# Weight ring deepened from three slots to four with the low split made in place, and the streamed modulation rows moved to a four-slot ring

A Trainium2 kernel in raw Bass, reviewed for correctness before it was run.

## The reference

~~~python
import jax, jax.numpy as jnp
from jax import lax
import numpy as np
D_MODEL = 1024
BATCH = 1
SEQ = 128
DEPTH = 2
DEC_BATCH = 1
DEC_SEQ = 256
PAST_LEN = 128
GRID_W = 64
N_HEADS = 8
N_KV_HEADS = 2
HEAD_DIM = 64
GQA_GROUP = N_HEADS // N_KV_HEADS
AXIS_ROPE_DIM = HEAD_DIM // 2
ROPE_THETA = 10000.0
Q_BLOCK = 128
ATT_Q = N_HEADS * HEAD_DIM
ATT_KV = N_KV_HEADS * HEAD_DIM
CONV_CH = 512
CONV_K = 31
FOURIER_GROUPS = 4
FOURIER_GROUP_CH = 128
FOURIER_CH = FOURIER_GROUPS * FOURIER_GROUP_CH
SGU_GROUPS = 4
SGU_GROUP_CH = 128
SGU_CH = SGU_GROUPS * SGU_GROUP_CH
CHUNK = 128
FFN_DIM = 2816
N_SUBLAYERS = 3
N_MOD = 3 * N_SUBLAYERS
EVEN_IN = ATT_Q + 2 * ATT_KV + 2 * CONV_CH
EVEN_OUT = ATT_Q + CONV_CH
ODD_IN = FOURIER_CH + 2 * SGU_CH
ODD_OUT = FOURIER_CH + SGU_CH
N_EVEN = (DEPTH + 1) // 2
N_ODD = DEPTH // 2
RMS_EPS = 1e-6
LN_EPS = 1e-5
kernel_name = 'hybrid_diffusion_prefix_trunk_step'
def rms_norm(x, g):
    xf = x.astype(jnp.float32)
    y = xf * lax.rsqrt(jnp.mean(xf * xf, axis=-1, keepdims=True) + RMS_EPS)
    return (y * g.astype(jnp.float32)).astype(x.dtype)
def layer_norm(x, g, b):
    xf = x.astype(jnp.float32)
    mu = jnp.mean(xf, axis=-1, keepdims=True)
    xc = xf - mu
    var = jnp.mean(xc * xc, axis=-1, keepdims=True)
    return (xc * lax.rsqrt(var + LN_EPS) * g.astype(jnp.float32) + b.astype(jnp.float32)).astype(x.dtype)
def adaln(cond, w, b):
    return (jax.nn.silu(cond) @ w + b).reshape(cond.shape[0], N_MOD, D_MODEL)
def modulate(x, g, shift, scale):
    return rms_norm(x, g) * (1 + scale) + shift
def swiglu(h, w_in, w_out):
    gate, up = jnp.split(h @ w_in, 2, axis=-1)
    return (jax.nn.silu(gate) * up) @ w_out
def rope_tables(rows):
    t = jnp.arange(rows * GRID_W)
    row = (t // GRID_W).astype(jnp.float32)
    col = (t % GRID_W).astype(jnp.float32)
    inv_freq = 1.0 / (ROPE_THETA ** (jnp.arange(0, AXIS_ROPE_DIM, 2, dtype=jnp.float32) / AXIS_ROPE_DIM))
    ang = jnp.concatenate([row[:, None] * inv_freq, col[:, None] * inv_freq], axis=-1)
    return jnp.cos(ang), jnp.sin(ang)
def apply_rope(x, cos, sin):
    xf = x.astype(jnp.float32).reshape(*x.shape[:-1], HEAD_DIM // 2, 2)
    x0, x1 = xf[..., 0], xf[..., 1]
    cs = cos[None, :, None, :]
    sn = sin[None, :, None, :]
    out = jnp.stack([x0 * cs - x1 * sn, x0 * sn + x1 * cs], axis=-1)
    return out.reshape(x.shape).astype(x.dtype)
def block_attention(q, k, v):
    bsz, lq = q.shape[0], q.shape[1]
    nb = lq // Q_BLOCK
    qb = q.reshape(bsz, nb, Q_BLOCK, N_KV_HEADS, GQA_GROUP, HEAD_DIM).swapaxes(0, 1)
    scale = HEAD_DIM ** -0.5
    def one_block(qblk):
        s = jnp.einsum('bqkgd,bskd->bkgqs', qblk, k).astype(jnp.float32) * scale
        p = jax.nn.softmax(s, axis=-1).astype(v.dtype)
        return jnp.einsum('bkgqs,bskd->bqkgd', p, v)
    out = lax.map(one_block, qb)
    return out.swapaxes(0, 1).reshape(bsz, lq, ATT_Q)
def depthwise_conv(x, w, b):
    y = lax.conv_general_dilated(
        x, w[:, None, :], window_strides=(1,), padding=[(CONV_K // 2, CONV_K // 2)],
        dimension_numbers=('NWC', 'WIO', 'NWC'), feature_group_count=x.shape[-1])
    return y + b
def even_mixer(h, w_in, w_out, q_g, k_g, conv_w, conv_b, cn_g, cn_b, rope, ctx_kv):
    bsz, length, _ = h.shape
    q, k, v, a = jnp.split(h @ w_in, [ATT_Q, ATT_Q + ATT_KV, ATT_Q + 2 * ATT_KV], axis=-1)
    q = rms_norm(q.reshape(bsz, length, N_HEADS, HEAD_DIM), q_g)
    k = rms_norm(k.reshape(bsz, length, N_KV_HEADS, HEAD_DIM), k_g)
    v = v.reshape(bsz, length, N_KV_HEADS, HEAD_DIM)
    if ctx_kv is None:
        own_kv = (k, v)
        attn = block_attention(q, k, v)
    else:
        cos, sin = rope
        ck, cv = ctx_kv
        attn = block_attention(apply_rope(q, cos, sin),
                               jnp.concatenate([ck, apply_rope(k, cos, sin)], axis=1),
                               jnp.concatenate([cv, v], axis=1))
        own_kv = None
    glu = a[..., :CONV_CH] * jax.nn.sigmoid(a[..., CONV_CH:])
    conv = jax.nn.silu(layer_norm(depthwise_conv(glu, conv_w, conv_b), cn_g, cn_b))
    return jnp.concatenate([attn, conv], axis=-1) @ w_out, own_kv
def odd_mixer(h, w_in, w_out, sn_g, sn_b, w_s, b_s):
    bsz, length, _ = h.shape
    f, u, v = jnp.split(h @ w_in, [FOURIER_CH, FOURIER_CH + SGU_CH], axis=-1)
    f = f.reshape(bsz, length, FOURIER_GROUPS, FOURIER_GROUP_CH).astype(jnp.float32)
    four = jnp.fft.fft2(f, axes=(1, 3), norm='ortho').real.astype(h.dtype).reshape(bsz, length, FOURIER_CH)
    v = layer_norm(v, sn_g, sn_b).reshape(bsz, length // CHUNK, CHUNK, SGU_GROUPS, SGU_GROUP_CH)
    v = jnp.einsum('gpq,bnqgc->bnpgc', w_s, v) + jnp.swapaxes(b_s, 0, 1)[:, :, None]
    sgu = u * v.reshape(bsz, length, SGU_CH)
    return jnp.concatenate([four, sgu], axis=-1) @ w_out, None
def macaron_layer(x, mod, norm_g, ffn_in, ffn_out, mixer):
    m = mod[:, :, None, :]
    x = x + 0.5 * m[:, 2] * swiglu(modulate(x, norm_g[0], m[:, 0], m[:, 1]), ffn_in[0], ffn_out[0])
    mixed, own_kv = mixer(modulate(x, norm_g[1], m[:, 3], m[:, 4]))
    x = x + m[:, 5] * mixed
    x = x + 0.5 * m[:, 8] * swiglu(modulate(x, norm_g[2], m[:, 6], m[:, 7]), ffn_in[1], ffn_out[1])
    return x, own_kv
def run_stream(x, cond, rope, ctx_k, ctx_v, w_mod, b_mod, norm_g, ffn_w_in, ffn_w_out,
               ev_w_in, ev_w_out, q_norm_g, k_norm_g, conv_w, conv_b, conv_norm_g, conv_norm_b,
               od_w_in, od_w_out, sgu_norm_g, sgu_norm_b, sgu_w, sgu_b):
    ks, vs = [], []
    for layer in range(DEPTH):
        mod = adaln(cond, w_mod[layer], b_mod[layer])
        j = layer // 2
        if layer % 2 == 0:
            ctx_kv = None if ctx_k is None else (ctx_k[:, j], ctx_v[:, j])
            def mixer(h):
                return even_mixer(h, ev_w_in[j], ev_w_out[j], q_norm_g[j], k_norm_g[j], conv_w[j],
                                  conv_b[j], conv_norm_g[j], conv_norm_b[j], rope, ctx_kv)
        else:
            def mixer(h):
                return odd_mixer(h, od_w_in[j], od_w_out[j], sgu_norm_g[j], sgu_norm_b[j],
                                 sgu_w[j], sgu_b[j])
        x, own_kv = macaron_layer(x, mod, norm_g[layer], ffn_w_in[layer], ffn_w_out[layer], mixer)
        if own_kv is not None:
            ks.append(own_kv[0])
            vs.append(own_kv[1])
    return x, ks, vs
def setup_inputs(seed: int = 0) -> dict:
    key = jax.random.key(seed)
    ks = jax.random.split(key, 25)
    def nrm(k, shape, s):
        return jax.random.normal(k, shape, jnp.float32) * s
    return {
        'x_prompt': nrm(ks[0], (BATCH, SEQ, D_MODEL), 1.0),
        'x_sample': nrm(ks[1], (DEC_BATCH, DEC_SEQ, D_MODEL), 1.0),
        'cache_k': nrm(ks[2], (DEC_BATCH, N_EVEN, PAST_LEN, N_KV_HEADS, HEAD_DIM), 1.0),
        'cache_v': nrm(ks[3], (DEC_BATCH, N_EVEN, PAST_LEN, N_KV_HEADS, HEAD_DIM), 1.0),
        'c': nrm(ks[4], (DEC_BATCH, D_MODEL), 1.0),
        'c_ctx': nrm(ks[5], (D_MODEL,), 1.0),
        'w_mod': nrm(ks[6], (DEPTH, D_MODEL, N_MOD * D_MODEL), 0.3 * D_MODEL ** -0.5),
        'b_mod': nrm(ks[7], (DEPTH, N_MOD * D_MODEL), 0.01),
        'norm_g': 1.0 + nrm(ks[8], (DEPTH, N_SUBLAYERS, D_MODEL), 0.05),
        'ffn_w_in': nrm(ks[9], (DEPTH, 2, D_MODEL, 2 * FFN_DIM), D_MODEL ** -0.5),
        'ffn_w_out': nrm(ks[10], (DEPTH, 2, FFN_DIM, D_MODEL), FFN_DIM ** -0.5),
        'ev_w_in': nrm(ks[11], (N_EVEN, D_MODEL, EVEN_IN), D_MODEL ** -0.5),
        'ev_w_out': nrm(ks[12], (N_EVEN, EVEN_OUT, D_MODEL), EVEN_OUT ** -0.5),
        'q_norm_g': 1.0 + nrm(ks[13], (N_EVEN, HEAD_DIM), 0.05),
        'k_norm_g': 1.0 + nrm(ks[14], (N_EVEN, HEAD_DIM), 0.05),
        'conv_w': nrm(ks[15], (N_EVEN, CONV_K, CONV_CH), CONV_K ** -0.5),
        'conv_b': nrm(ks[16], (N_EVEN, CONV_CH), 0.01),
        'conv_norm_g': 1.0 + nrm(ks[17], (N_EVEN, CONV_CH), 0.05),
        'conv_norm_b': nrm(ks[18], (N_EVEN, CONV_CH), 0.01),
        'od_w_in': nrm(ks[19], (N_ODD, D_MODEL, ODD_IN), D_MODEL ** -0.5),
        'od_w_out': nrm(ks[20], (N_ODD, ODD_OUT, D_MODEL), ODD_OUT ** -0.5),
        'sgu_norm_g': 1.0 + nrm(ks[21], (N_ODD, SGU_CH), 0.05),
        'sgu_norm_b': nrm(ks[22], (N_ODD, SGU_CH), 0.01),
        'sgu_w': nrm(ks[23], (N_ODD, SGU_GROUPS, CHUNK, CHUNK), CHUNK ** -0.5),
        'sgu_b': 1.0 + nrm(ks[24], (N_ODD, SGU_GROUPS, CHUNK), 0.01),
    }
def reference(x_prompt, x_sample, cache_k, cache_v, c, c_ctx, w_mod, b_mod, norm_g, ffn_w_in,
              ffn_w_out, ev_w_in, ev_w_out, q_norm_g, k_norm_g, conv_w, conv_b, conv_norm_g,
              conv_norm_b, od_w_in, od_w_out, sgu_norm_g, sgu_norm_b, sgu_w, sgu_b):
    weights = (w_mod, b_mod, norm_g, ffn_w_in, ffn_w_out, ev_w_in, ev_w_out, q_norm_g, k_norm_g,
               conv_w, conv_b, conv_norm_g, conv_norm_b, od_w_in, od_w_out, sgu_norm_g,
               sgu_norm_b, sgu_w, sgu_b)
    y_prompt, ctx_ks, ctx_vs = run_stream(x_prompt, c_ctx[None, :], None, None, None, *weights)
    new_cache_k = jnp.stack(ctx_ks, axis=1)
    new_cache_v = jnp.stack(ctx_vs, axis=1)
    rows = x_sample.shape[1] // GRID_W
    rope = rope_tables(rows)
    y_sample, _, _ = run_stream(x_sample, c, rope, cache_k, cache_v, *weights)
    return (y_prompt, y_sample, new_cache_k, new_cache_v)
_drawn_inputs = setup_inputs
def setup_inputs(seed=0):
    import zlib
    import numpy as np
    out = dict(_drawn_inputs(seed))
    spreads = {}
    factors = {'cache_k': 8.0,
     'cache_v': 8.0,
     'b_mod': 3.836,
     'q_norm_g': 8.0,
     'conv_b': 8.0,
     'conv_norm_g': 8.0,
     'conv_norm_b': 8.0,
     'sgu_norm_g': 8.0,
     'sgu_norm_b': 8.0,
     'sgu_b': 8.0}
    for name, (base, spread) in spreads.items():
        noise = np.random.default_rng([zlib.crc32(name.encode()), seed]).standard_normal(out[name].shape)
        drawn = base * np.exp(spread * noise) if base else spread * noise
        out[name] = __import__('jax').numpy.asarray(drawn.astype(out[name].dtype))
    for name, factor in factors.items():
        out[name] = (out[name] * factor).astype(out[name].dtype)
    return out
~~~

## The kernel before

This version passed the check below.

Parts that the change does not touch are left out, as marked.

~~~python
from contextlib import ExitStack
import numpy as np
import concourse.bass as bass
import concourse.mybir as mybir
FP32 = mybir.dt.float32
F32R = mybir.dt.float32r
ALU = mybir.AluOpType
ACT = mybir.ActivationFunctionType
AX = mybir.AxisListType
P = 128
D_MODEL, CTX, LAT, PAST = 1024, 128, 256, 128
TOK = CTX + LAT
TT = TOK // P
SEGS = [(0, 0, CTX), (1, CTX, TOK)]
KT = D_MODEL // P
FFN = 2816
FT = FFN // P
HEADS, KV_HEADS, HD = 8, 2, 64
QT = HEADS * HD // P
GRID_W, THETA = 64, 10000.0
CONV_CH, CONV_K = 512, 31
CT = CONV_CH // P
PADW = CONV_K // 2
PAD_AT = [PADW, 2 * PADW + CTX]
PAD_N = 3 * PADW + TOK
CONV_N = PAD_N - (CONV_K - 1)
CONV_AT = [0, CTX + PADW]
N_MOD = 9
N_SUB = 6
MODT = N_MOD * KT
RMS_EPS, LN_EPS = 1e-6, 1e-5
EARLY_TAPS = 3
POOL_TILES, TAP_BUFS = [0, 3], 2
DVE_TILES = [1, 2]
RING = 3
MRING = 3
UNIT = 2048
HALF = UNIT // 2
FFN_OUT_UNITS = FT // 2
FFN_UNITS = FT + FFN_OUT_UNITS
M0_UNITS, M1_UNITS = 11, 10
_sizes = [FFN_UNITS, M0_UNITS, FFN_UNITS, FFN_UNITS, M1_UNITS, FFN_UNITS]
UNIT0 = [sum(_sizes[:i]) for i in range(6)]
UNITS = sum(_sizes)
PAIR = 2 * P
PAIR_TILES = 2
GROUPS_FIRST = 3
LOOPS = (FT - 1) // RING
FIRST_TILES = MRING * GROUPS_FIRST * PAIR_TILES
MOD_TILES = 2 * MODT - FIRST_TILES
TILES_BEFORE = {0: 3, 2: 0, 3: 0, 5: 2}
TILE_LOOPS = {0: LOOPS, 2: LOOPS, 3: LOOPS, 5: 2}
TILES_OUT = {0: [3, 3] + [2] * 8, 2: [2] + [1] * 9, 3: [3] + [2] * 8 + [0], 5: [0] * 10}
TILE0, _t = {}, 0
for _s in (0, 2, 3, 5):
    TILE0[_s] = _t
    _t += TILES_BEFORE[_s] + MRING * TILE_LOOPS[_s] + sum(TILES_OUT[_s])
assert _t == MOD_TILES and MRING == RING
LAYER_PAIRS = MODT // PAIR_TILES
FFN_OF = {0: (0, 0), 2: (0, 1), 3: (1, 0), 5: (1, 1)}
COND_ROWS = 32
COND_AT = 2 * (MRING - 1)
A_BMOD, A_NORM_G, A_ROWS = 0, MODT, MODT + N_SUB * KT
B_BMOD, B_CONV_B = 0, MODT
B_CN_G, B_CN_B, B_SN_G, B_SN_B = (B_CONV_B + CT * i for i in range(1, 5))
B_QG = B_CONV_B + 5 * CT
B_KG, B_ROWS = B_QG + 1, B_QG + 2
R_SWAP, R_COS, R_SIN, R_N = 0, P, P + LAT, P + 2 * LAT
F_CH, F_LAT, F_CTX, F_N = 0, 2 * P, 2 * P + 4 * LAT, 2 * P + 4 * LAT + 2 * P
def shape_constants():
# ... lines 71 to 78 left out
    sin = np.repeat(np.sin(ang), 2, axis=1).T * np.tile([-1.0, 1.0], half)[:, None]
    rope = np.concatenate([swap, np.tile(cos, (2, 1)), np.tile(sin, (2, 1))], axis=1)
# ... lines 81 to 88 left out
def weight_units(ffn_w_in, ffn_w_out, ev_w_in, ev_w_out, od_w_in, od_w_out):
# ... lines 90 to 112 left out
    for j, (kt0, d0) in enumerate(((0, 4), (0, 0), (4, 0), (4, 4))):
        out_block(UNIT0[4] + 6 + j, od_w_out[0], kt0, d0)
    return units.reshape(UNITS, P, UNIT)
def modulation_pairs(w_mod):
    n = MRING * GROUPS_FIRST
    w = w_mod[0, :, 0:n * PAIR].reshape(KT, P, n, PAIR).transpose(2, 1, 0, 3)
    return np.ascontiguousarray(w, dtype=np.float32).reshape(n, P, UNIT)
def modulation_rows(w_mod):
    w = w_mod.transpose(0, 2, 1).reshape(2 * MODT, P, D_MODEL)[FIRST_TILES:]
    return np.ascontiguousarray(w, dtype=np.float32)
def build(nc, x_prompt, x_sample, cache_k, cache_v, c, c_ctx, b_mod, norm_g,
          q_norm_g, k_norm_g, conv_w, conv_b, conv_norm_g, conv_norm_b,
          sgu_norm_g, sgu_norm_b, sgu_w, sgu_b, k_ident, k_rope, k_fourier, w_units, w_pairs, w_rows,
          y_prompt, y_sample, new_cache_k, new_cache_v):
    ctx = ExitStack()
    with ctx:
        def sb(name, shape, dt=FP32, stack=ctx):
            return stack.enter_context(nc.sbuf_tensor(name, shape, dt))
        def sem(name):
            return ctx.enter_context(nc.semaphore(name))
        w_raw = sb("w_raw", [P, RING, UNIT])
        w_hi = sb("w_hi", [P, RING, UNIT], F32R)
        w_lo = sb("w_lo", [P, RING, UNIT], F32R)
        m_raw = sb("m_raw", [P, MRING, UNIT])
        x = sb("x", [P, KT, TOK])
        a_hi = sb("a_hi", [P, KT, TOK], F32R)
        a_lo = sb("a_lo", [P, KT, TOK], F32R)
        ident = sb("ident", [P, P])
        ones = sb("ones", [P, P])
        ones_mean = sb("ones_mean", [P, P])
        vec_a = sb("vec_a", [P, A_ROWS])
        vec_b = sb("vec_b", [P, B_ROWS])
        conv_wt = sb("conv_wt", [P, CT, CONV_K])
        cond = sb("cond", [P, KT, COND_AT + COND_ROWS])
        mod_pick = sb("mod_pick", [P, 2 * MRING])
        mod_part = sb("mod_part", [P, PAIR])
        mod_cols = sb("mod_cols", [P, 2 * MODT, 2])
        m_shift = sb("m_shift", [P, N_SUB, KT, 2])
        m_scale = sb("m_scale", [P, N_SUB, KT, 2])
# ... lines 152 to 202 left out
        fourier = sb("fourier", [P, F_N], stack=r)
        ws_nat = sb("ws_nat", [P, CT, P], stack=r)
        ws_t = sb("ws_t", [P, CT, P], stack=r)
        bs = sb("bs", [P, CT, P], stack=r)
        r.close()
        ps = ctx.enter_context(nc.psum_tensor("ps", [P, 8, 512], FP32))
        raw_in = [sem(f"raw_in{i}") for i in range(RING)]
        hi_done = sem("hi_done")
        lo_done = sem("lo_done")
        unit_done = sem("unit_done")
        mod_in = [sem(f"mod_in{i}") for i in range(MRING)]
        mod_used = sem("mod_used")
        tile_in = [sem(f"tile_in{i}") for i in range(MRING)]
        half_used, tile_used = sem("half_used"), sem("tile_used")
        rows_in, silu_rows = sem("rows_in"), sem("silu_rows")
        part_copied = sem("part_copied")
        cols_done = sem("cols_done")
        cols_copied = sem("cols_copied")
        const_in, cond_in, x_in = sem("const_in"), sem("cond_in"), sem("x_in")
        cond_t = sem("cond_t")
        vectors_in = sem("vectors_in")
        setup = sem("setup")
        pick_ready = sem("pick_ready")
        rows_t, rows_c = sem("rows_t"), sem("rows_c")
        cond_ready = sem("cond_ready")
# ... lines 228 to 254 left out
        ln_added = sem("ln_added")
        o_in, o_copied, o_t, o_tc, o_z_done, o_z_copied, o_sgu, o_bias, o_four = (
            sem(n) for n in ("o_in", "o_copied", "o_t", "o_tc", "o_z_done", "o_z_copied", "o_sgu", "o_bias",
                             "o_four"))
        block = ctx.enter_context(nc.Block())
        def slot(u):
            return u % RING
        def probs(m):
            return e_sig if m % 2 else prob
        def conv_sum():
            return rot[:].rearrange("p a b -> p (a b)")[:, 0:CONV_N]
        def mod_rows(b):
            return m_raw[:, b, 0:D_MODEL]
        def cond_row(cnd):
            return m_raw[:, cnd, D_MODEL:UNIT]
        def row_products():
            return m_raw[:, 2, D_MODEL:UNIT]
        @block.sync
        def _(sp):
            def load_unit(u, i=0):
                sp.wait_ge(lo_done, u + 1 + RING * i)
                sp.dma_start(w_raw[:, slot(u), :].unsqueeze(1),
                             w_units[bass.ds(u + i * RING, 1)].rearrange("u p n -> p u n")).then_inc(raw_in[slot(u)], 16)
            def load_pair(group, b, i=0):
                sp.wait_ge(mod_used, MRING * group + b + 1 + MRING * i)
                sp.dma_start(m_raw[:, b, :].unsqueeze(1),
                             w_pairs[bass.ds(MRING * group + b + i * MRING, 1)].rearrange("u p n -> p u n")
                             ).then_inc(mod_in[b], 16)
            def load_tile(n, i=0):
                if n >= MRING:
                    sp.wait_ge(tile_used, n - MRING + 1 + MRING * i)
                sp.dma_start(mod_rows(n % MRING).unsqueeze(1),
                             w_rows[bass.ds(n + MRING * i, 1)].rearrange("t p n -> p t n")).then_inc(tile_in[n % MRING], 16)
            def load_ffn(s):
                u0, n = UNIT0[s], TILE0[s]
                if s == 0:
                    for pair in range(MRING, MRING * GROUPS_FIRST):
                        if pair == MRING * GROUPS_FIRST - 2:
                            load_unit(u0)
                        load_pair(pair // MRING, pair % MRING)
                else:
                    load_unit(u0)
                load_unit(u0 + 1)
                load_unit(u0 + 2)
                if s == 0:
                    sp.wait_ge(mod_used, MRING * (GROUPS_FIRST + 1))
                    for cnd, src in enumerate((c_ctx.unsqueeze(0), c)):
                        sp.dma_start(cond_row(cnd), src.to_broadcast([P, D_MODEL])).then_inc(rows_in, 16)
                for _ in range(TILES_BEFORE[s]):
                    load_tile(n)
                    n += 1
                done = 0
                for rounds, with_tiles in ((TILE_LOOPS[s], True), (LOOPS - TILE_LOOPS[s], False)):
                    if rounds:
                        with sp.Fori(0, rounds) as i:
                            for b in range(RING):
                                load_unit(u0 + 3 + RING * done + b, i)
                                if with_tiles:
                                    load_tile(n + b, i)
                        done += rounds
                n += MRING * TILE_LOOPS[s]
                for j, tiles in enumerate(TILES_OUT[s]):
                    if j < FFN_OUT_UNITS - 2:
                        load_unit(u0 + FT + 2 + j)
                    for _ in range(tiles):
                        load_tile(n)
                        n += 1
            sp.dma_start(ident[:], k_ident).then_inc(const_in, 16)
            sp.dma_start(cond_rows[0:KT, :], c_ctx.rearrange("(r n) -> r n", n=P)).then_inc(cond_in, 16)
            sp.dma_start(cond_rows[KT:2 * KT, :], c[0].rearrange("(r n) -> r n", n=P)).then_inc(cond_in, 16)
            for b in range(MRING):
                load_pair(0, b)
            sp.dma_start(x_nat[:, 0, :], x_prompt[0]).then_inc(x_in, 16)
            sp.dma_start(x_nat[:, 1:TT, :], x_sample[0].rearrange("(a p) n -> p a n", p=P)).then_inc(x_in, 16)
            load_ffn(0)
            u = UNIT0[1]
            for n in range(5):
                load_unit(u + n)
            sp.wait_ge(a_ready, 2 * KT)
            sp.wait_ge(unit_done, RING + UNIT0[1])
            for dst, src in ((rope[:], k_rope), (ck_nat[:], cache_k[0, 0].rearrange("t g d -> t (g d)")),
                             (v_nat[:, TT, :], cache_v[0, 0].rearrange("t g d -> t (g d)"))):
                sp.dma_start(dst, src).then_inc(e_in, 16)
            for n in range(5, M0_UNITS):
                load_unit(u + n)
# ... lines 340 to 342 left out
            for j in range(M1_UNITS):
                load_unit(u + j)
                if j == 3:
                    sp.wait_ge(a_ready, 5 * KT)
                    sp.wait_ge(unit_done, RING + u)
                    for dst, src in ((fourier[:], k_fourier), (ws_nat[:], sgu_w[0].rearrange("g p q -> p g q"))):
                        sp.dma_start(dst, src).then_inc(o_in, 16)
                    for g in range(CT):
                        sp.dma_start(bs[:, g, :], sgu_b[0, g:g + 1, :].to_broadcast([P, P])).then_inc(o_in, 16)
            load_ffn(5)
            for tt in range(TT):
                sp.wait_ge(out_c, tt + 1)
                dst = y_prompt[0] if tt == 0 else y_sample[0, (tt - 1) * P:tt * P, :]
                sp.dma_start(dst, x_nat[:, tt, :]).then_inc(out_done, 16)
            sp.wait_ge(out_done, 16 * TT)
            sp.wait_ge(cache_out, 32)
        @block.gpsimd
        def _(pool):
# ... lines 361 to 363 left out
            def add_squares(n):
                for d in range(1, ADDED):
# ... lines 366 to 368 left out
                    first = n_sq[:, 0, :] if d == 1 else n_acc[:]
                    nc.gpsimd.tensor_tensor(n_acc[:], first, n_sq[:, d, :], ALU.add).then_inc(acc_done, 1)
            add_squares(0)
            add_squares(1)
            pool.wait_ge(unit_done, RING + UNIT0[1])
            pool.wait_ge(a_ready, 2 * KT)
            nc.gpsimd.memset(padded[:], 0.0).then_inc(e_zero, 1)
# ... lines 376 to 411 left out
        def _(act):
# ... lines 413 to 431 left out
            def split(u, i=0):
                act.wait_ge(raw_in[slot(u)], 16 * (u // RING + 1) + 16 * i)
                act.wait_ge(unit_done, u + 1 + RING * i)
                nc.scalar.activation(w_hi[:, slot(u), :], w_raw[:, slot(u), :], ACT.Copy).then_inc(hi_done, 1)
            def preload(n, func):
                nc.scalar.activation(warm[:, n:n + 1], ones[:, 0:1], func)
# ... lines 438 to 444 left out
            def norm(n):
                for d in range(KT):
                    for cnd, lo, hi in SEGS:
                        act.wait_ge(full_done, 2 * (KT * n + d) + cnd + 1)
                        nc.scalar.activation(a_hi[:, d, lo:hi], n_full[:, d, lo:hi], ACT.Identity,
                                             bias=m_shift[:, n, d, cnd:cnd + 1]).then_inc(a_hi_done, 1)
            def ffn(s):
                u0, f = UNIT0[s], FFN_AT[s]
                def step(t, b, i):
                    split(u0 + t + 2, i)
                    act.wait_ge(unit_done, RING + u0 + t + 1 + RING * i)
                    act.wait_ge(h_ready, FT * f + t + 1 + RING * i)
                    nc.scalar.activation(glu[:, 0, :], ps[:, 2 * b, 0:TOK], ACT.Silu).then_inc(silu_done, 1)
                    act.wait_ge(prod_done, RING + FT * f + t + 1 + RING * i)
                    nc.scalar.activation(h_hi[:, bass.ds(t + RING * i, 1), :], glu[:],
                                         ACT.Copy).then_inc(h_hi_done, 1)
                step(0, 0, 0)
                with act.Fori(0, LOOPS) as i:
                    for b in range(RING):
                        step(1 + b, (1 + b) % RING, i)
                split(u0 + FT + 2)
                ahead = min(FFN_UNITS - FT - 2, UNITS - (u0 + FT + 3))
                with act.Fori(0, ahead // RING) as i:
                    for b in range(RING):
                        split(u0 + FT + 3 + b, i)
                for b in range(ahead // RING * RING, ahead):
                    split(u0 + FT + 3 + b)
                if s < 5:
                    split(u0 + FFN_UNITS + 1)
            norm_stats(0)
            for v in range(2):
                act.wait_ge(rows_t, v + 1)
# ... lines 477 to 484 left out
            for cnd in range(2):
                nc.scalar.activation(cond_row(cnd), cond_row(cnd), ACT.Silu).then_inc(silu_rows, 1)
            ffn(0)
            norm_stats(1)
            norm(1)
            u = UNIT0[1]
            def sigmoid(n, j):
                act.wait_ge(unit_done, RING + u + n + 1)
                if j >= 2:
                    act.wait_ge(glu_done, j - 1)
# ... lines 495 to 514 left out
            for n in range(2, 5):
                split(u + n + 2)
                tap_products(0, 6 * n - 8, 6 * n - 2)
                act.wait_ge(unit_done, RING + u + n + 1)
                for h in range(2):
                    m = 2 * (n - 2) + h
# ... lines 521 to 611 left out
            for j in range(6):
                split(u + j + 2)
                act.wait_ge(unit_done, RING + u + j + 1)
                for h in range(2):
                    n = 2 * j + h
# ... lines 617 to 658 left out
        def _(dve):
            self_n = [0]
            def mark(ins):
                ins.then_inc(dve_self, 1)
                self_n[0] += 1
                return self_n[0]
            def split(u, i=0):
                dve.wait_ge(hi_done, u + 1 + RING * i)
                nc.vector.tensor_tensor(w_lo[:, slot(u), :], w_raw[:, slot(u), :], w_hi[:, slot(u), :].bitcast(FP32),
                                        ALU.subtract).then_inc(lo_done, 1)
            def part_copy(g, i=0):
                dve.wait_ge(mod_used, MRING * (g + 2) + MRING * i)
                if g:
                    dve.wait_ge(cols_done, g + i)
                nc.vector.tensor_copy(mod_part[:], ps[:, 6, 0:PAIR]).then_inc(part_copied, 1)
            def cols_copy(g, i=0):
                dve.wait_ge(cols_done, g + 1 + i)
                n = MRING * PAIR_TILES
                dst = mod_cols[:, bass.ds(n * g + n * i, n), :].rearrange("p (a q) c -> p q a c", a=MRING)
                nc.vector.tensor_copy(dst, ps[:, 7, 0:2 * n].rearrange("p (q a c) -> p q a c", q=PAIR_TILES, a=MRING)
                                      ).then_inc(cols_copied, 1)
            def mod_tile(n, i=0):
                dve.wait_ge(tile_in[n % MRING], 16 * (n // MRING + 1) + 16 * i)
                if n:
                    dve.wait_ge(half_used, n + MRING * i)
                for cnd, out, done in ((0, row_products(), half_used), (1, mod_rows(n % MRING), tile_used)):
                    nc.vector.scalar_tensor_tensor(
                        out, mod_rows(n % MRING), 1.0, cond_row(cnd), ALU.mult, ALU.mult,
                        accum_out=mod_cols[:, bass.ds(FIRST_TILES + n + MRING * i, 1), cnd]).then_inc(done, 1)
            def mod_ready(tiles):
                dve.wait_ge(cols_copied, 1 + GROUPS_FIRST)
                if tiles > FIRST_TILES:
                    dve.wait_ge(tile_used, tiles - FIRST_TILES)
            def bias(s, which):
                layer, m = s // 3, 3 * (s % 3) + which
                v, base = (vec_a, A_BMOD) if layer == 0 else (vec_b, B_BMOD)
                return v[:, base + m * KT:base + (m + 1) * KT].unsqueeze(2).to_broadcast([P, KT, 2])
            def raw_mod(s, which):
                t = (s // 3) * MODT + (3 * (s % 3) + which) * KT
                return mod_cols[:, t:t + KT, :]
            def modulation_in(s):
                dve.wait_ge(rows_c, 2)
                mod_ready((3 * s + 2) * KT)
                mark(nc.vector.tensor_tensor(m_shift[:, s], raw_mod(s, 0), bias(s, 0), ALU.add))
                dve.wait_ge(dve_self, mark(nc.vector.tensor_tensor(m_scale[:, s], raw_mod(s, 1), bias(s, 1), ALU.add)))
                g = vec_a[:, A_NORM_G + s * KT:A_NORM_G + (s + 1) * KT].unsqueeze(2).to_broadcast([P, KT, 2])
                dve.wait_ge(dve_self, mark(nc.vector.scalar_tensor_tensor(
                    m_scale[:, s], m_scale[:, s], 1.0, g, ALU.add, ALU.mult)))
            def modulation_gate(s):
# ... lines 708 to 710 left out
                if s % 3 != 1:
                    dve.wait_ge(dve_self, mark(nc.vector.tensor_scalar(m_gate[:, s], m_gate[:, s], 0.5, None, ALU.mult)))
            def residual(s, d):
                for cnd, lo, hi in SEGS:
                    ins = nc.vector.scalar_tensor_tensor(x[:, d, lo:hi], ps[:, d, lo:hi], m_gate[:, s, d, cnd:cnd + 1],
                                                         x[:, d, lo:hi], ALU.mult, ALU.add)
                ins.then_inc(x_ready, 1)
            def norm_stats(n, unit=None):
                if unit is not None:
                    split(unit)
                dve.wait_ge(stat_done, n + 1)
                nc.vector.tensor_scalar(stat[:, 0:TT], ps[:, 0, 0:TT], 1.0 / D_MODEL, RMS_EPS,
                                        ALU.mult, ALU.add).then_inc(ms_done, 1)
                dve.wait_ge(root_done, n + 1)
                dve.wait_ge(dve_self, mark(nc.vector.reciprocal(stat[:, 8:8 + TT], stat[:, 4:4 + TT])))
                nc.vector.tensor_tensor(n_diag[:], ident[:].unsqueeze(1).to_broadcast([P, TT, P]),
                                        stat[:, 8:8 + TT].unsqueeze(2).to_broadcast([P, TT, P]), ALU.mult).then_inc(diag_done, 1)
            def norm(n):
                bank = BC_BANK[n]
                dve.wait_ge(bc_done, n + 1)
                for d in range(KT + 1):
                    if d < KT:
                        for cnd, lo, hi in SEGS:
                            nc.vector.scalar_tensor_tensor(n_full[:, d, lo:hi], ps[:, bank, lo:hi],
                                                           m_scale[:, n, d, cnd:cnd + 1], x[:, d, lo:hi],
                                                           ALU.mult, ALU.mult).then_inc(full_done, 1)
                    if d >= 1:
                        e = d - 1
                        for cnd, lo, hi in SEGS:
                            dve.wait_ge(a_hi_done, 2 * (KT * n + e) + cnd + 1)
                            ins = nc.vector.scalar_tensor_tensor(a_lo[:, e, lo:hi], n_full[:, e, lo:hi],
                                                                 m_shift[:, n, e, cnd:cnd + 1],
                                                                 a_hi[:, e, lo:hi].bitcast(FP32), ALU.add, ALU.subtract)
                        ins.then_inc(a_ready, 1)
            def ffn(s):
                u0, f, n = UNIT0[s], FFN_AT[s], TILE0[s]
                def step(t, b, i, tile):
                    split(u0 + t + 2, i)
                    dve.wait_ge(silu_done, FT * f + t + 1 + RING * i)
                    nc.vector.tensor_tensor(glu[:, 0, :], glu[:, 0, :], ps[:, 2 * b + 1, 0:TOK],
                                            ALU.mult).then_inc(prod_done, 1)
                    dve.wait_ge(h_hi_done, FT * f + t + 1 + RING * i)
                    nc.vector.tensor_tensor(h_lo[:, bass.ds(t + RING * i, 1), :], glu[:],
                                            h_hi[:, bass.ds(t + RING * i, 1), :].bitcast(FP32),
                                            ALU.subtract).then_inc(h_ready, 1)
                    if tile is not None:
                        mod_tile(tile, i)
                if s == 0:
                    dve.wait_ge(silu_rows, 2)
                for _ in range(TILES_BEFORE[s]):
                    mod_tile(n)
                    n += 1
                step(0, 0, 0, None)
                done = 0
                for rounds, with_tiles in ((TILE_LOOPS[s], True), (LOOPS - TILE_LOOPS[s], False)):
                    if rounds:
                        with dve.Fori(0, rounds) as i:
                            for b in range(RING):
                                step(1 + RING * done + b, (1 + b) % RING, i, n + b if with_tiles else None)
                        done += rounds
                n += MRING * TILE_LOOPS[s]
                for j, tiles in enumerate(TILES_OUT[s]):
                    if u0 + FT + 2 + j < UNITS:
                        split(u0 + FT + 2 + j)
                    for _ in range(tiles):
                        mod_tile(n)
                        n += 1
                modulation_gate(s)
                for d in range(KT):
                    if d < KT - 1:
                        dve.wait_ge(y_done, (KT - 1) * f + M_Y[s] + d + 1)
                    else:
                        dve.wait_ge(unit_done, RING + u0 + FFN_UNITS)
                    residual(s, d)
                if s < 5:
                    modulation_in(s + 1)
            dve.sem_inc(lo_done, RING)
            dve.sem_inc(part_copied, 1)
            dve.sem_inc(cols_copied, 1)
# ... lines 790 to 845 left out
            NS = 2 * TT * (QT + 1)
            dve.wait_ge(qk_stat, 1)
            nc.vector.tensor_scalar(stat[:, 0:NS], ps[:, 6, 0:NS], 1.0 / HD, RMS_EPS, ALU.mult, ALU.add).then_inc(qk_ms, 1)
            dve.wait_ge(qk_root, 1)
            dve.wait_ge(dve_self, mark(nc.vector.reciprocal(stat_row[:, 0:NS], stat_row[:, 0:NS])))
            nc.vector.tensor_copy(qk_wide[:], stat_row[:, 0:NS].unsqueeze(2).to_broadcast([P, NS, HD])).then_inc(qk_wide_done, 1)
            split(u + 7)
            taps(1, 28, CONV_K)
            glu_mul(2)
            for j in range(QT + 1):
                dve.wait_ge(qk_bc, j + 1)
                col = B_QG if j < QT else B_KG
                nc.vector.scalar_tensor_tensor(qk[:, j, :], qk[:, j, :], vec_b[:, col:col + 1], ps[:, BC_BANKS[j], 0:TOK],
                                               ALU.mult, ALU.mult).then_inc(qk_normed, 1)
            dve.wait_ge(e_in, 48)
            dve.wait_ge(qk_normed, QT + 1)
# ... lines 862 to 875 left out
            def attention(m):
# ... lines 877 to 881 left out
                dve.wait_ge(dve_self, a)
                nc.vector.tensor_scalar(smaxn[:, at], smax[:, at], -(HD ** -0.5), None, ALU.mult).then_inc(max_done, 1)
            def normalize(m):
                width = CTX if m % TT == 0 else LAT + PAST
# ... lines 886 to 923 left out
            def layer_norm_scale(m, bank, diag):
                dve.wait_ge(ln_stat, m + 1)
                nc.vector.tensor_scalar(stat[:, 0:TT], ps[:, bank, 0:TT], 1.0 / CONV_CH, LN_EPS, ALU.mult, ALU.add).then_inc(ln_ms, 1)
                dve.wait_ge(ln_root, m + 1)
                dve.wait_ge(dve_self, mark(nc.vector.reciprocal(stat[:, 8:8 + TT], stat_row[:, 0:TT])))
# ... lines 929 to 938 left out
            for j in range(CT):
                nc.vector.tensor_tensor(qk_sq[:, j, :].rearrange("p (a b) -> p a b", a=TT),
                                        qk[:, j, :].rearrange("p (a b) -> p a b", a=TT),
                                        ps[:, 4:4 + TT, TOK:], ALU.mult).then_inc(ln_y, 1)
            for j in range(CT):
                mix_low(QT + j, qk[:, j, :])
            split(u + 11)
            for d in range(KT):
                if d % 4 < 3:
                    dve.wait_ge(y_done, (KT - 1) + (d // 4) * 3 + d % 4 + 1)
                else:
                    dve.wait_ge(unit_done, RING + u + 10 + d // 4)
                residual(1, d)
            modulation_in(2)
# ... lines 953 to 970 left out
            for j in range(CT):
                nc.vector.tensor_tensor(o_sq[:, j, :], o_v[:, j, :], ps[:, 4, 0:TOK], ALU.mult).then_inc(ln_y, 1)
            split(u + 8)
            for g in range(CT):
# ... lines 975 to 981 left out
            for g in range(CT):
# ... lines 983 to 987 left out
                dve.wait_ge(o_copied, 12)
                nc.vector.tensor_tensor(o_sq[:, g, :], o_sq[:, g, :], o_u[:, g, :], ALU.mult).then_inc(o_bias, 1)
            for g in range(CT):
                dve.wait_ge(mix_hi, 2 * QT + 2 * CT + g + 1)
# ... lines 992 to 996 left out
            for d in range(KT):
                if d % 4 < 3:
                    dve.wait_ge(y_done, 3 * (KT - 1) + 6 + (d // 4) * 3 + d % 4 + 1)
                else:
                    dve.wait_ge(unit_done, RING + u + 9 + d // 4)
                residual(4, d)
            modulation_in(5)
# ... lines 1004 to 1007 left out
        def _(pe):
# ... lines 1009 to 1015 left out
            def in_unit(u, banks, i=0):
                pe.wait_ge(lo_done, RING + u + 1 + RING * i)
                for k in range(KT):
                    for h in range(2):
                        ins = three(ps[:, banks + h, 0:TOK], tile_of(w_hi, u, h * KT + k), tile_of(w_lo, u, h * KT + k),
                                    a_hi[:, k, :], a_lo[:, k, :], k == 0, k == KT - 1)
                ins.then_inc(unit_done, 1)
            def first_units(u, banks, n, together=True):
                if not together:
                    for k in range(KT):
                        pe.wait_ge(a_ready, KT * n + k + 1)
                        if k == 0:
                            pe.wait_ge(lo_done, RING + u + 1)
                        for h in range(2):
                            ins = three(ps[:, banks[0] + h, 0:TOK], tile_of(w_hi, u, h * KT + k),
                                        tile_of(w_lo, u, h * KT + k), a_hi[:, k, :], a_lo[:, k, :], k == 0, k == KT - 1)
                    ins.then_inc(unit_done, 1)
                    in_unit(u + 1, banks[1])
                    return
                for m in range(2):
                    pe.wait_ge(lo_done, RING + u + m + 1)
                for k in range(KT):
                    pe.wait_ge(a_ready, KT * n + k + 1)
                    for m in range(2):
# ... lines 1040 to 1042 left out
                        if k == KT - 1:
                            ins.then_inc(unit_done, 1)
            def mod_sums(g, b, i=0):
                pe.wait_ge(mod_in[b], 16 * (g + 1) + 16 * i)
# ... lines 1047 to 1073 left out
            def norm_spread(n):
                pe.wait_ge(diag_done, n + 1)
                spread(BC_BANK[n], n_diag).then_inc(bc_done, 1)
            def norm(n):
                norm_sums(n)
                norm_spread(n)
            def ffn(s):
                u0, f = UNIT0[s], FFN_AT[s]
                def step(t, i):
                    pe.wait_ge(prod_done, FT * f + t + 1 + RING * i)
                    in_unit(u0 + t, 2 * (t % RING), i)
                first_units(u0, (0, 2), s, s != 0)
                with pe.Fori(0, LOOPS - 1) as i:
                    for b in range(RING):
                        step(2 + b, i)
                for t in range(2 + RING * (LOOPS - 1), FT):
                    step(t, 0)
                def out_unit(u, t, i, first=False):
                    pe.wait_ge(lo_done, RING + u + 1 + RING * i)
                    for h in range(2):
                        fm = bass.ds(2 * t + h + 2 * RING * i, 1)
                        mhi, mlo = h_hi[:, fm, :], h_lo[:, fm, :]
                        for d in (2, 3, 4, 5, 6, 7, 0, 1) if first else range(KT):
                            if first and h == 0 and d in (2, 4, 0):
                                pe.wait_ge(prod_done, RING + FT * f + FT - {2: 2, 4: 1, 0: 0}[d])
                            ins = three(ps[:, d:d + 1, 0:TOK], tile_of(w_hi, u, h * KT + d), tile_of(w_lo, u, h * KT + d),
                                        mhi, mlo, first and h == 0, False)
                    ins.then_inc(unit_done, 1)
                pe.wait_ge(h_ready, 1 + FT * f + 2)
                out_unit(u0 + FT, 0, 0, True)
                pe.wait_ge(h_ready, 1 + FT * (f + 1))
                with pe.Fori(0, (FFN_OUT_UNITS - 2) // RING) as i:
                    for b in range(RING):
                        out_unit(u0 + FT + 1 + b, 1 + b, i)
                u = u0 + FFN_UNITS - 1
                pe.wait_ge(lo_done, RING + u + 1)
                for d in range(KT):
                    for h in range(2):
                        ft = FT - 2 + h
                        ins = three(ps[:, d, 0:TOK], tile_of(w_hi, u, h * KT + d), tile_of(w_lo, u, h * KT + d),
                                    h_hi[:, ft, :], h_lo[:, ft, :], False, h == 1)
                    ins.then_inc(y_done if d < KT - 1 else unit_done, 1)
            def proj_out(u, kt0, d0, last, ready, beside=None):
                pe.wait_ge(lo_done, RING + u + 1)
                for d in range(4):
                    for k in range(4):
                        if d == 0:
                            pe.wait_ge(mix_ready, ready + k + 1)
                        at = k * 4 + d
                        ins = three(ps[:, d0 + d, 0:TOK], tile_of(w_hi, u, at), tile_of(w_lo, u, at),
                                    a_hi[:, kt0 + k, :], a_lo[:, kt0 + k, :], not last and k == 0, last and k == 3)
                    if last:
                        ins.then_inc(y_done if d < 3 else unit_done, 1)
                    if d == 2 and beside is not None:
                        beside()
                if not last:
                    ins.then_inc(unit_done, 1)
            pe.sem_inc(unit_done, RING)
            pe.sem_inc(mod_used, MRING)
# ... lines 1133 to 1347 left out
FFN_AT = {0: 0, 2: 1, 3: 2, 5: 3}
M_Y = {0: 0, 2: 6, 3: 6, 5: 12}
O_BANK = [0, 2, 6, 0, 2, 6]
O_ZBANK = [0, 1, 2, 3, 5, 0]
O_VBANK = [7, 1, 2]
GLU_BANK = [0, 6, 4, 6]
QKV_BANK = {2: 2, 3: 4, 4: 0}
BC_BANKS = [0, 1, 2, 3, 7]
SWAP_BANKS = [(0, 2, 2), (2, 4, 0), (4, 5, 1)]
ADDED = KT - 2
SCORE_BANK = [4, 2]
PAIR_STEPS = QT * TT
BC_BANK = [5, 5, 7, 7, 7, 7]
_INS = ["x_prompt", "x_sample", "cache_k", "cache_v", "c", "c_ctx", "b_mod", "norm_g", "q_norm_g", "k_norm_g",
        "conv_w", "conv_b", "conv_norm_g", "conv_norm_b", "sgu_norm_g", "sgu_norm_b", "sgu_w", "sgu_b"]
_PROJECTIONS = ["ffn_w_in", "ffn_w_out", "ev_w_in", "ev_w_out", "od_w_in", "od_w_out"]
_OUTS = [(1, CTX, D_MODEL), (1, LAT, D_MODEL), (1, 1, CTX, KV_HEADS, HD), (1, 1, CTX, KV_HEADS, HD)]
def kernel(**inputs):
# ... lines 1366 to 1374 left out
    for name, a in named.items():
        arrays[f"in_{name}"] = a
        args.append(nc.dram_tensor(f"in_{name}", a.shape, mybir.dt.from_np(a.dtype), kind="ExternalInput").ap())
    for i, shape in enumerate(_OUTS):
        args.append(nc.dram_tensor(f"out_{i}", shape, FP32, kind="ExternalOutput").ap())
# ... lines 1380 to 1383 left out
~~~

## The change

The change deepens the weight pipeline to four units without using more SBUF. `w_lo` is allocated over `w_raw`, so the residual of the split overwrites the raw weights, and a slot is reloaded only once TensorE has consumed its unit. The streamed modulation rows get their own four-deep ring (`TRING`), cut from halves of `m_raw`, with a separate `m_prod` scratch. The FFN loops are re-cut into two leading steps plus five rounds of four, using all eight PSUM banks for gate and up.

~~~diff
--- before.py
+++ after.py
@@ -31,10 +31,11 @@
 RMS_EPS, LN_EPS = 1e-6, 1e-5
 EARLY_TAPS = 3
 POOL_TILES, TAP_BUFS = [0, 3], 2
 DVE_TILES = [1, 2]
-RING = 3
+RING = 4
 MRING = 3
+TRING = 4
 UNIT = 2048
 HALF = UNIT // 2
 FFN_OUT_UNITS = FT // 2
 FFN_UNITS = FT + FFN_OUT_UNITS
@@ -44,19 +45,19 @@
 UNITS = sum(_sizes)
 PAIR = 2 * P
 PAIR_TILES = 2
 GROUPS_FIRST = 3
-LOOPS = (FT - 1) // RING
+LOOPS = (FT - 2) // RING
 FIRST_TILES = MRING * GROUPS_FIRST * PAIR_TILES
 MOD_TILES = 2 * MODT - FIRST_TILES
-TILES_BEFORE = {0: 3, 2: 0, 3: 0, 5: 2}
+TILES_BEFORE = {0: 3, 2: 0, 3: 0, 5: 0}
 TILE_LOOPS = {0: LOOPS, 2: LOOPS, 3: LOOPS, 5: 2}
-TILES_OUT = {0: [3, 3] + [2] * 8, 2: [2] + [1] * 9, 3: [3] + [2] * 8 + [0], 5: [0] * 10}
+TILES_OUT = {0: [3] * 3 + [2] * 7, 2: [2, 2] + [1] * 8, 3: [2] * 10, 5: [0] * 10}
 TILE0, _t = {}, 0
 for _s in (0, 2, 3, 5):
     TILE0[_s] = _t
-    _t += TILES_BEFORE[_s] + MRING * TILE_LOOPS[_s] + sum(TILES_OUT[_s])
-assert _t == MOD_TILES and MRING == RING
+    _t += TILES_BEFORE[_s] + TRING * TILE_LOOPS[_s] + sum(TILES_OUT[_s])
+assert _t == MOD_TILES and TRING == RING
 LAYER_PAIRS = MODT // PAIR_TILES
 FFN_OF = {0: (0, 0), 2: (0, 1), 3: (1, 0), 5: (1, 1)}
 COND_ROWS = 32
 COND_AT = 2 * (MRING - 1)
@@ -129,12 +130,15 @@
         def sb(name, shape, dt=FP32, stack=ctx):
             return stack.enter_context(nc.sbuf_tensor(name, shape, dt))
         def sem(name):
             return ctx.enter_context(nc.semaphore(name))
-        w_raw = sb("w_raw", [P, RING, UNIT])
+        r = ExitStack()
+        w_raw = sb("w_raw", [P, RING, UNIT], stack=r)
+        r.close()
+        w_lo = sb("w_lo", [P, RING, UNIT], F32R)
         w_hi = sb("w_hi", [P, RING, UNIT], F32R)
-        w_lo = sb("w_lo", [P, RING, UNIT], F32R)
         m_raw = sb("m_raw", [P, MRING, UNIT])
+        m_prod = sb("m_prod", [P, D_MODEL])
         x = sb("x", [P, KT, TOK])
         a_hi = sb("a_hi", [P, KT, TOK], F32R)
         a_lo = sb("a_lo", [P, KT, TOK], F32R)
         ident = sb("ident", [P, P])
@@ -211,9 +215,9 @@
         lo_done = sem("lo_done")
         unit_done = sem("unit_done")
         mod_in = [sem(f"mod_in{i}") for i in range(MRING)]
         mod_used = sem("mod_used")
-        tile_in = [sem(f"tile_in{i}") for i in range(MRING)]
+        tile_in = [sem(f"tile_in{i}") for i in range(TRING)]
         half_used, tile_used = sem("half_used"), sem("tile_used")
         rows_in, silu_rows = sem("rows_in"), sem("silu_rows")
         part_copied = sem("part_copied")
         cols_done = sem("cols_done")
@@ -263,29 +267,27 @@
             return e_sig if m % 2 else prob
         def conv_sum():
             return rot[:].rearrange("p a b -> p (a b)")[:, 0:CONV_N]
         def mod_rows(b):
-            return m_raw[:, b, 0:D_MODEL]
+            return m_raw[:, b // 2, b % 2 * D_MODEL:(b % 2 + 1) * D_MODEL]
         def cond_row(cnd):
-            return m_raw[:, cnd, D_MODEL:UNIT]
-        def row_products():
-            return m_raw[:, 2, D_MODEL:UNIT]
+            return mod_rows(TRING + cnd)
         @block.sync
         def _(sp):
             def load_unit(u, i=0):
-                sp.wait_ge(lo_done, u + 1 + RING * i)
+                sp.wait_ge(unit_done, u + 1 + RING * i)
                 sp.dma_start(w_raw[:, slot(u), :].unsqueeze(1),
                              w_units[bass.ds(u + i * RING, 1)].rearrange("u p n -> p u n")).then_inc(raw_in[slot(u)], 16)
             def load_pair(group, b, i=0):
                 sp.wait_ge(mod_used, MRING * group + b + 1 + MRING * i)
                 sp.dma_start(m_raw[:, b, :].unsqueeze(1),
                              w_pairs[bass.ds(MRING * group + b + i * MRING, 1)].rearrange("u p n -> p u n")
                              ).then_inc(mod_in[b], 16)
             def load_tile(n, i=0):
-                if n >= MRING:
-                    sp.wait_ge(tile_used, n - MRING + 1 + MRING * i)
-                sp.dma_start(mod_rows(n % MRING).unsqueeze(1),
-                             w_rows[bass.ds(n + MRING * i, 1)].rearrange("t p n -> p t n")).then_inc(tile_in[n % MRING], 16)
+                if n >= TRING:
+                    sp.wait_ge(tile_used, n - TRING + 1 + TRING * i)
+                sp.dma_start(mod_rows(n % TRING).unsqueeze(1),
+                             w_rows[bass.ds(n + TRING * i, 1)].rearrange("t p n -> p t n")).then_inc(tile_in[n % TRING], 16)
             def load_ffn(s):
                 u0, n = UNIT0[s], TILE0[s]
                 if s == 0:
                     for pair in range(MRING, MRING * GROUPS_FIRST):
@@ -311,12 +313,11 @@
                                 load_unit(u0 + 3 + RING * done + b, i)
                                 if with_tiles:
                                     load_tile(n + b, i)
                         done += rounds
-                n += MRING * TILE_LOOPS[s]
+                n += TRING * TILE_LOOPS[s]
                 for j, tiles in enumerate(TILES_OUT[s]):
-                    if j < FFN_OUT_UNITS - 2:
-                        load_unit(u0 + FT + 2 + j)
+                    load_unit(u0 + FT + 1 + j)
                     for _ in range(tiles):
                         load_tile(n)
                         n += 1
             sp.dma_start(ident[:], k_ident).then_inc(const_in, 16)
@@ -458,11 +459,12 @@
                     act.wait_ge(prod_done, RING + FT * f + t + 1 + RING * i)
                     nc.scalar.activation(h_hi[:, bass.ds(t + RING * i, 1), :], glu[:],
                                          ACT.Copy).then_inc(h_hi_done, 1)
                 step(0, 0, 0)
+                step(1, 1, 0)
                 with act.Fori(0, LOOPS) as i:
                     for b in range(RING):
-                        step(1 + b, (1 + b) % RING, i)
+                        step(2 + b, (2 + b) % RING, i)
                 split(u0 + FT + 2)
                 ahead = min(FFN_UNITS - FT - 2, UNITS - (u0 + FT + 3))
                 with act.Fori(0, ahead // RING) as i:
                     for b in range(RING):
@@ -677,15 +679,15 @@
                 dst = mod_cols[:, bass.ds(n * g + n * i, n), :].rearrange("p (a q) c -> p q a c", a=MRING)
                 nc.vector.tensor_copy(dst, ps[:, 7, 0:2 * n].rearrange("p (q a c) -> p q a c", q=PAIR_TILES, a=MRING)
                                       ).then_inc(cols_copied, 1)
             def mod_tile(n, i=0):
-                dve.wait_ge(tile_in[n % MRING], 16 * (n // MRING + 1) + 16 * i)
+                dve.wait_ge(tile_in[n % TRING], 16 * (n // TRING + 1) + 16 * i)
                 if n:
-                    dve.wait_ge(half_used, n + MRING * i)
-                for cnd, out, done in ((0, row_products(), half_used), (1, mod_rows(n % MRING), tile_used)):
+                    dve.wait_ge(half_used, n + TRING * i)
+                for cnd, out, done in ((0, m_prod[:], half_used), (1, mod_rows(n % TRING), tile_used)):
                     nc.vector.scalar_tensor_tensor(
-                        out, mod_rows(n % MRING), 1.0, cond_row(cnd), ALU.mult, ALU.mult,
-                        accum_out=mod_cols[:, bass.ds(FIRST_TILES + n + MRING * i, 1), cnd]).then_inc(done, 1)
+                        out, mod_rows(n % TRING), 1.0, cond_row(cnd), ALU.mult, ALU.mult,
+                        accum_out=mod_cols[:, bass.ds(FIRST_TILES + n + TRING * i, 1), cnd]).then_inc(done, 1)
             def mod_ready(tiles):
                 dve.wait_ge(cols_copied, 1 + GROUPS_FIRST)
                 if tiles > FIRST_TILES:
                     dve.wait_ge(tile_used, tiles - FIRST_TILES)
@@ -760,16 +762,17 @@
                 for _ in range(TILES_BEFORE[s]):
                     mod_tile(n)
                     n += 1
                 step(0, 0, 0, None)
+                step(1, 1, 0, None)
                 done = 0
                 for rounds, with_tiles in ((TILE_LOOPS[s], True), (LOOPS - TILE_LOOPS[s], False)):
                     if rounds:
                         with dve.Fori(0, rounds) as i:
                             for b in range(RING):
-                                step(1 + RING * done + b, (1 + b) % RING, i, n + b if with_tiles else None)
+                                step(2 + RING * done + b, (2 + b) % RING, i, n + b if with_tiles else None)
                         done += rounds
-                n += MRING * TILE_LOOPS[s]
+                n += TRING * TILE_LOOPS[s]
                 for j, tiles in enumerate(TILES_OUT[s]):
                     if u0 + FT + 2 + j < UNITS:
                         split(u0 + FT + 2 + j)
                     for _ in range(tiles):
@@ -1082,30 +1085,31 @@
                 def step(t, i):
                     pe.wait_ge(prod_done, FT * f + t + 1 + RING * i)
                     in_unit(u0 + t, 2 * (t % RING), i)
                 first_units(u0, (0, 2), s, s != 0)
-                with pe.Fori(0, LOOPS - 1) as i:
+                with pe.Fori(0, LOOPS) as i:
                     for b in range(RING):
                         step(2 + b, i)
-                for t in range(2 + RING * (LOOPS - 1), FT):
-                    step(t, 0)
                 def out_unit(u, t, i, first=False):
                     pe.wait_ge(lo_done, RING + u + 1 + RING * i)
                     for h in range(2):
                         fm = bass.ds(2 * t + h + 2 * RING * i, 1)
                         mhi, mlo = h_hi[:, fm, :], h_lo[:, fm, :]
-                        for d in (2, 3, 4, 5, 6, 7, 0, 1) if first else range(KT):
-                            if first and h == 0 and d in (2, 4, 0):
-                                pe.wait_ge(prod_done, RING + FT * f + FT - {2: 2, 4: 1, 0: 0}[d])
+                        for d in (4, 5, 6, 7, 0, 1, 2, 3) if first else range(KT):
+                            if first and h == 0 and d % 2 == 0:
+                                pe.wait_ge(prod_done, RING + FT * f + FT - {4: 3, 6: 2, 0: 1, 2: 0}[d])
                             ins = three(ps[:, d:d + 1, 0:TOK], tile_of(w_hi, u, h * KT + d), tile_of(w_lo, u, h * KT + d),
                                         mhi, mlo, first and h == 0, False)
                     ins.then_inc(unit_done, 1)
                 pe.wait_ge(h_ready, 1 + FT * f + 2)
                 out_unit(u0 + FT, 0, 0, True)
                 pe.wait_ge(h_ready, 1 + FT * (f + 1))
-                with pe.Fori(0, (FFN_OUT_UNITS - 2) // RING) as i:
+                rounds = (FFN_OUT_UNITS - 2) // RING
+                with pe.Fori(0, rounds) as i:
                     for b in range(RING):
                         out_unit(u0 + FT + 1 + b, 1 + b, i)
+                for t in range(1 + RING * rounds, FFN_OUT_UNITS - 1):
+                    out_unit(u0 + FT + t, t, 0)
                 u = u0 + FFN_UNITS - 1
                 pe.wait_ge(lo_done, RING + u + 1)
                 for d in range(KT):
                     for h in range(2):
~~~

## The check

The check is the build for the chip, then a run in the instruction-level simulator with its race detector on. The run must end, and the outputs must be finite and agree with the reference within bounds. The ways it can end:

A. it passes
B. a data race: two accesses to the same memory (SBUF, PSUM or DRAM) that nothing orders, a PSUM bank conflict among them
C. a semaphore race: a wait that different increments can meet, or an increment or clear that is not ordered with a wait and can change what the wait sees
D. deadlock or hang: instructions wait on each other for ever, whether the build finds the cycle, the simulator stops, or the run times out
E. NaN or inf turns up in an output or on the way
F. wrong values: finite, but they differ from the reference by more than the check allows
G. a read of memory that was never written or still holds another tile's data, or an access out of bounds
H. the build refuses the kernel: no space, an operand or instruction that the hardware rules do not allow, or a check of the builder such as low-precision accumulation
I. the chip stops the program with an error

## The review, before the run

**In-place split.** `w_raw` is closed before `w_lo` is allocated, so the two should share an address, as the other closed stacks do.
- ScalarE reads raw before `hi_done`. VectorE waits on `hi_done`, reads raw and high, and writes low over the same elements.
- TensorE waits on `lo_done`. SP reloads after `sp.wait_ge(unit_done, u + 1 + RING * i)`, which with the initial `RING` means unit u-4 is consumed.
- That chain orders the DMA against every earlier reader and writer. Safe.

**Space.** Three tensors of 24 KiB per partition become two of 32 KiB, plus 4 KiB for `m_prod`. The total falls by 4 KiB.

**Unit counts.** `LOOPS` = (22-2)//4 = 5.
- SP loads 0–2, 3–22 and 23–32, which is 33 units.
- ScalarE splits 2–23, 24, then 25–33 as two rounds and one left over, then 34.
- TensorE runs input steps 2–21. Its output units are 22, 23–30, 31 and 32.
- Slots stay static because each trip adds a multiple of four.

**PSUM.** Step t uses banks 2(t%4) and the next one, behind product t-4.
- The first output unit visits banks 4–7, 0–3, waiting for 19, 20, 21 and 22 products. This matches t = 18, 19, 20, 21.
- Banks 6 and 7 are new to the FFN input. Their earlier modulation and norm reads precede `a_ready`, which TensorE has already waited on. Safe.

**Deadlock.** Load u waits for unit u-4, and nothing later in SP's order is needed for that unit. In the output phase, tile n needs tile n-4, and the split ahead of that tile uses a unit already requested. No cycle found.

**Tile totals.** 46 + 32 + 40 + 8 = 126 = `MOD_TILES`. `modulation_in` for sublayers 1 to 5 needs 22, 46, 70, 94 and 118 tiles, and the last gate 126, at the right times.

**Row ring.** This is the place that deserves the least trust. The reuse wait in `load_tile` is chosen at build time:

`if n >= TRING:` / `sp.wait_ge(tile_used, n - TRING + 1 + TRING * i)`

In sublayer 0, `TILES_BEFORE[0]` is still 3, so the dynamic loop emits `load_tile(n + b, i)` with n + b = 3, 4, 5, 6. For 3 the test is false and no wait is emitted. The same instruction is reused on all five trips, loading tiles 3, 7, 11, 15 and 19 into `mod_rows(3)`. Only tile 3 may go without a wait. Formerly the threshold was 3, so the body's first tile carried its wait.

Other edges might cover tile 7, on trip i = 1:
- The last tile wait before it is `load_tile(6, 0)`, which asks `tile_used >= 3`. That covers tiles 0–2 only, and tile 7 needs 4.
- `load_unit(u0 + 3, 1)` asks `unit_done >= 8`, so units 0–3 are done.
- Unit 3 needs `lo_done` for unit 3, which VectorE produces at the start of `step(1)`. Its product wait is met by the initial count.
- VectorE touches tile 3 only after `step(2)`, so TensorE's progress does not imply it.

In general, trip i needs 4i uses, the tile waits give 4i-1 and the unit wait gives 4i-2. The DMA of tile 7 is therefore unordered with both `scalar_tensor_tensor` instructions of tile 3, one of which also writes `mod_rows(3)`. It is also unordered with the DMA of tile 3 itself.

The same gap lets both DMAs count on `tile_in[3]` around the wait for 16. A semaphore complaint is the nearest alternative, but the memory conflict should appear first, when the second DMA writes. Real timing probably keeps the values right, since tile 3 is likely used during unit 3, but a detector that follows ordering would still object.

Later sublayers start at tiles 46, 78 and 118, so their waits are present. `mod_tile` waits on `half_used` correctly. Numerics are unchanged.

Chances: A 0.09, B 0.66, C 0.15, D 0.03, E 0.01, F 0.03, G 0.01, H 0.02, I 0.00.

Forecast: B

## The result

The version failed with a data race.

~~~text
RaceCondition: Single-core race (core 0)
WRITE(m_raw) without proper synchronization with prior op WRITE(m_raw) which is DVE instruction #72, but this WRITE is only synchronized with DVE instructions through #65. The current op is SDMA packets on HWDGE queue of SP (qSPDynamicHW) engines 0,1,2,3,4,5,6,7,8,9,10,11,12,13,14,15 (#31 on engine 0).
Prior Instruction I-2621 : DVE TensorScalarPtr out=[dt.float32@m_raw_set+3072:[[6144, 128], [1, 1024]], dt.float32@mod_cols_set:R[DVE_tmp_2619][[288, 128], [2, 1]]] in=[dt.float32@m_raw_set+3072:[[6144, 128], [1, 1024]], 1, dt.float32@m_raw_set+5120:[[6144, 128], [1, 1024]]] op0=AluOpType.mult reverse0=False op1=AluOpType.mult reverse1=False apply_transpose=False is_tensor_scalar_addr=False is_scalar_tensor_tensor=True is_tensor_tensor_scan=False negate_second_output=False  update:S[tile_used]++1
Current Instruction I-108 :  SP DMACopy out=[dt.float32@m_raw_set+3072:[[6144, 128], [1, 1024]], R64[SP_bcreg0_lo:SP_bcreg0_hi]] in=[dt.float32@in_w_rows_set:R[SP_tmp_106][[1024, 128], [1, 1024]], R64[SP_bcreg0_lo:SP_bcreg0_hi]] queue=qSPDynamicHW mode=Copy oob_is_err=True cce_op=AluOpType.bypass single_packet=False ant_dge_precooked=True  update:S[tile_in3]+=16
~~~

## The repair

A later version passed the same check. Against the failing version:

~~~diff
--- before.py
+++ after.py
@@ -43,21 +43,21 @@
 _sizes = [FFN_UNITS, M0_UNITS, FFN_UNITS, FFN_UNITS, M1_UNITS, FFN_UNITS]
 UNIT0 = [sum(_sizes[:i]) for i in range(6)]
 UNITS = sum(_sizes)
 PAIR = 2 * P
 PAIR_TILES = 2
 GROUPS_FIRST = 3
 LOOPS = (FT - 2) // RING
 FIRST_TILES = MRING * GROUPS_FIRST * PAIR_TILES
 MOD_TILES = 2 * MODT - FIRST_TILES
-TILES_BEFORE = {0: 3, 2: 0, 3: 0, 5: 0}
+TILES_BEFORE = {0: TRING, 2: 0, 3: 0, 5: 0}
 TILE_LOOPS = {0: LOOPS, 2: LOOPS, 3: LOOPS, 5: 2}
-TILES_OUT = {0: [3] * 3 + [2] * 7, 2: [2, 2] + [1] * 8, 3: [2] * 10, 5: [0] * 10}
+TILES_OUT = {0: [3] * 2 + [2] * 8, 2: [2, 2] + [1] * 8, 3: [2] * 10, 5: [0] * 10}
 TILE0, _t = {}, 0
 for _s in (0, 2, 3, 5):
     TILE0[_s] = _t
     _t += TILES_BEFORE[_s] + TRING * TILE_LOOPS[_s] + sum(TILES_OUT[_s])
 assert _t == MOD_TILES and TRING == RING
 LAYER_PAIRS = MODT // PAIR_TILES
 FFN_OF = {0: (0, 0), 2: (0, 1), 3: (1, 0), 5: (1, 1)}
 COND_ROWS = 32
 COND_AT = 2 * (MRING - 1)
~~~

## Why

**The lines.** The change raises the row ring from three slots to four but leaves sublayer 0 with three tiles before its loop (`TILES_BEFORE = {0: 3, ...`). SP then emits the loop body as `load_tile(n + b, i)` with n + b = 3, 4, 5, 6. The reuse wait stands under a Python test on the static part of the tile number:

`if n >= TRING:` / `sp.wait_ge(tile_used, n - TRING + 1 + TRING * i)`

For n = 3 the test is false, so the loop body holds a load of slot 3 with no wait. `sp.Fori` runs that same body for all five trips, loading tiles 3, 7, 11, 15 and 19 into `mod_rows(3)`. Only tile 3 may go without a wait. Before the change the threshold was `MRING` = 3, equal to the tiles loaded ahead, so the first tile of the body carried its wait.

**The message.** With `mod_rows(b)` at `b // 2` and `b % 2`, slot 3 begins at element 2048 + 1024 = 3072, which is the `m_raw_set+3072` of both instructions. The second input, `m_raw_set+5120`, is `cond_row(1)` = `mod_rows(5)`. The prior instruction is therefore the second product of a slot 3 tile, which writes over the rows and increments `tile_used`. The current one is the SP load that increments `tile_in3`.

**Which trip.** On trip i = 1, two edges could have ordered the load of tile 7:
- `load_tile(6, 0)` waited for `tile_used` >= 3, which covers tiles 0 to 2.
- `load_unit(u0 + 3, 1)` waited for `unit_done` >= 8, so unit 3 was consumed. That needs the split of unit 3, the first instruction of VectorE's `step(1)`.

After that split VectorE issues the product and low part of `step(1)`, the split, product and low part of `step(2)`, and the two products of tile 3. The last of these is seven instructions later. The tool says ordered through #65, conflict with #72, which differ by seven. This assumes one number per `nc.vector` call and none for waits, register or loop instructions. Later trips do not give seven, because the previous trip's `load_tile(6, i - 1)` then covers the tile whose second product is five instructions before the conflicting one. On SP, tile 7 is the 32nd DMA of its queue, which fits `#31` if counting starts at zero.

**The repair.** `TILES_BEFORE = {0: TRING, ...` loads tiles 0 to 3 outside the loop. The body then starts at n = 4, the test is true for every tile in it, and tile 4 + b + 4i waits for `tile_used` >= 1 + b + 4i, exactly the use of the tile four earlier. This is a cure: it emits the missing wait. It also keeps two loads from counting on `tile_in[3]` at once, because `tile_used` >= 4 follows VectorE's wait for tile 3's load.

The `TILES_OUT` edit only takes back the extra tile: 4 + 20 + 22 = 46, as 3 + 20 + 23 was. The assertion on `MOD_TILES` and the later `TILE0` values need that, but it does not touch the race. The in-place split, the `unit_done` reload wait, `m_prod` and the new bank order stand unchanged in the passing version.

The evidence does not show whether the failing version's values came out wrong, since the detector stopped the run.

## On a chip

It could also do harm on a chip, because nothing in the code makes SP hold tile 7 back until VectorE has finished tile 3. The load could replace rows still being read, or VectorE's product could land on the new rows, and either would put wrong sums in `mod_cols`; by the Trainium skill's page "DMA: Bandwidth & Descriptors", two loads in flight on one semaphore can also let a wait pass early. Whether real timing would hit the window is not run.

## The review in hindsight

The forecast was right, and the review named the load, the slot and the instruction that the tool printed. The deciding step was to put the Python constant into the loop body: "the dynamic loop emits `load_tile(n + b, i)` with n + b = 3, 4, 5, 6. For 3 the test is false and no wait is emitted." It then looked for another edge that might order tile 7 and showed that both candidates stop before tile 3's use. Its unit-wait edge, the split at the start of `step(1)`, is where the tool's #65 falls by count.

One small slip is the general line "the unit wait gives 4i-2". At i = 1 the split in `step(1)` comes after all three leading tiles, so that wait covers three uses, not two. Four are needed, so the conclusion stands.

## What to carry to other kernels

A wait under a build-time test inside a hardware loop is present or absent for every trip, so evaluate the test with the static index of the body and ask whether the answer holds for trip 1 as well as trip 0. When a ring whose reuse wait stands under such a test is deepened, check that the loads issued ahead of the loop are still at least as many as its slots; with fewer, the loop's first load loses its reuse wait. Before calling such a load unordered, count what its neighbours' waits on the same queue already guarantee. Totals that still add up, as `MOD_TILES` did here, say nothing about where the waits fall.
